# A change to a kernel

A Trainium2 kernel in raw Bass. Each change is traced through the code before it is run; then its result is given, and at the end why.

## The inputs

From the reference program:

~~~python
D_MODEL = 1024
BATCH = 1
SEQ = 256
DEPTH = 2
N_HEADS_A = 8
HEAD_DIM_A = 64
KV_LATENT = 256
IDX_HEADS = 8
IDX_DIM = 64
TOPK_MAX = 256
Q_BLOCK = 128
SSM_D_INNER = 1024
SSM_HEADS = 16
SSM_HEAD_DIM = SSM_D_INNER // SSM_HEADS
SSM_GROUPS = 2
SSM_STATE = 128
SSM_CONV = 4
SSM_CHUNK = 128
SC_WIDTH = D_MODEL
SC_CONV = 3
D_FF = -(-8 * D_MODEL // (3 * 256)) * 256
EPS = 1e-6
A_SIZES = (N_HEADS_A * HEAD_DIM_A, KV_LATENT, IDX_HEADS * IDX_DIM, IDX_DIM, IDX_HEADS)
B_SIZES = (SSM_D_INNER, SSM_D_INNER + 2 * SSM_GROUPS * SSM_STATE, SSM_HEADS)
D_IN_EVEN = sum(A_SIZES) + sum(B_SIZES)
D_OUT_EVEN = N_HEADS_A * HEAD_DIM_A + SSM_D_INNER
DEPTH_2 = 1
NORM_EPS = 1e-6
HG_HEADS = 4
HG_KDIM = 128
HG_VDIM = 128
HG_CHUNK = 64
HG_WIDTH = HG_HEADS * HG_KDIM
ATT_GROUPS = ((128, 1), (512, 4), (2048, 16))
ATT_N_GROUPS = 3
ATT_HEADS_PER_GROUP = 4
ATT_HEAD_DIM = 64
ATT_BLOCK = 128
ATT_WIDTH = ATT_N_GROUPS * ATT_HEADS_PER_GROUP * ATT_HEAD_DIM
PEER_HEADS = 8
def setup_inputs(seed=0):
    out = dict(first_inputs(seed))
    for name, value in second_inputs(seed + 1).items():
        if name != "x":
            out[name + "_2"] = value
    return out
def setup_inputs(seed=0):
    import zlib
    import numpy as np
    out = dict(_drawn_inputs(seed))
    spreads = {}
    factors = {'l0_kv_norm': 4.246,
     'l1_ffn_norm': 2.712,
     'norm1_g_2': 2.761,
     'hg_norm_g_2': 13.186,
     'hg_lb_logits_2': 43.493,
     'q_norm_g_2': 6.319,
     'k_norm_g_2': 25.147,
     'norm2_g_2': 24.288}
    for name, (base, spread) in spreads.items():
        noise = np.random.default_rng([zlib.crc32(name.encode()), seed]).standard_normal(out[name].shape)
        drawn = base * np.exp(spread * noise) if base else spread * noise
        out[name] = __import__('jax').numpy.asarray(drawn.astype(out[name].dtype))
    for name, factor in factors.items():
        out[name] = (out[name] * factor).astype(out[name].dtype)
    return out
~~~

## The kernel

This version passes the check below. Parts that the changes do not touch are left out, as marked.

~~~python
from contextlib import ExitStack
import concourse.bass as bass
import numpy as np
from concourse import mybir
ALU = mybir.AluOpType
ACT = mybir.ActivationFunctionType
AX = mybir.AxisListType
F32 = mybir.dt.float32
F32R = mybir.dt.float32r
U32 = mybir.dt.uint32
P = 128
S = 256
NT = S // P
D = 1024
KC = D // P
# ... lines 16 to 32 left out
PEER_H, PEER_K, NKEYS = 8, 16, 128
GATED = 56
EARLY = NKEYS - GATED
BUILD_ITERS = 2
BUILD_UNITS = GATED // BUILD_ITERS
PICKED = 32
T = S - PICKED
LANES = P // PICKED
FETCH = 3
GROUPS_OF_4 = T // 4
BUILD_GROUPS = GROUPS_OF_4 // BUILD_ITERS
assert BUILD_UNITS == BUILD_GROUPS
# ... lines 45 to 70 left out
class Phase:
    def __init__(self, name, iters, units, first):
        assert iters == 1 or units % SLOTS == 0
        self.name, self.iters, self.units, self.first = name, iters, units, first
# ... lines 75 to 79 left out
def stream_phases():
    out = [("l0_index", 1, 8),
           ("l0_feature", 1, 16),
           ("l0_z", 1, KC),
           ("l0_out", 1, 12)]
    out += pipeline_phases("ffn0", FC, 4, 2)
    out += pipeline_phases("sc", KC, 2, 3)
    out += pipeline_phases("ffn1", FC, 4, 2)
    out += [("l2_token", 1, KC + 2),
            ("l2_mix", 1, 24),
# ... lines 90 to 96 stand in the diff
        phases[name] = Phase(name, iters, units, first)
        first += iters * units
    return phases, first
PHASES, NUNITS = stream_phases()
def loop_turns(n, m, q):
    return len(range(q, n, m))
X_BANKS = (6, 7, 2, 3, 6, 7, 2, 3, 6, 7, 6, 7)
def bank_turns():
# ... lines 105 to 134 left out
    for n, name, chunks in ((1, "ffn0", FC), (2, "sc", KC), (3, "ffn1", FC)):
# ... lines 136 to 161 left out
    out += [(f"early{q}", 4 + q, EARLY // 4) for q in range(4)]
# ... lines 163 to 165 left out
    out += [(f"acc6_{k}", (4, 5, 0, 2, 3, 1, 7, 6)[k], 1) for k in range(8)]
    out += [(f"picked_rows{k}", (4, 0, 5, 2)[k], 1) for k in range(4)]
# ... lines 168 to 171 left out
    used, full, at = [0] * 8, [0] * 8, {}
    for name, bank, iters in bank_turns():
        at[name] = (bank, used[bank], full[bank])
# ... lines 175 to 179 left out
def build(nc, stream, x, vec, row, row2, kv_w, br_w, key_w, u_rows, v_rows, gain_row, spill, out):
# ... lines 181 to 185 left out
    with ctx:
# ... lines 187 to 301 left out
        G = arena[:, 0:NKEYS * T].rearrange("p (i t) -> p i t", t=T)
        copies = arena[:, NKEYS * T:NKEYS * T + D]
        fetched = arena[:, NKEYS * T + D:NKEYS * T + (1 + FETCH) * D].rearrange("p (b f) -> p b f", b=FETCH)
# ... lines 305 to 310 left out
        pick_rms = rows[:, 4 * PICKED:4 * PICKED + 1]
# ... lines 312 to 314 left out
        by_feature = G[:, GATED:GATED + KC, :]
# ... lines 316 to 336 left out
        def ev(name):
            if name not in events:
                events[name] = sem(name)
            return events[name]
        def number(phase, e, i=0, k=1, more=0):
# ... lines 342 to 346 left out
        def turn_of(phase, e, i=0, more=0):
# ... lines 348 to 350 left out
        def unit_in(phase, e, i=0):
# ... lines 352 to 356 left out
        def unit_used(phase, e, i=0):
# ... lines 358 to 360 left out
        def before_turn(name, i=0):
            bank, n, _ = TURNS[name]
            return bank_free[bank], i + n
        def fills(name):
            return bank_full[TURNS[name][0]], 1
        def full(name, i=0):
            bank, _, n = TURNS[name]
            return bank_full[bank], i + (n + 1)
        def frees(name):
            return bank_free[TURNS[name][0]], 1
        def read_out(name, i=0):
            bank, n, _ = TURNS[name]
            return bank_free[bank], i + (n + 1)
        def bank(name):
            return psum[TURNS[name][0]]
# ... lines 376 to 394 left out
        def over_chunks(eng, name, chunks, m, up, body, chain=None, per=0, second=None):
# ... lines 396 to 410 left out
            if second:
                second(f"{name}_tail", PHASES[f"{name}_tail"].units - 1, 0)
# ... lines 413 to 426 left out
        def _(sp):
            for t in range(NT):
                sp.dma_start(X[:, t, :], x[t * P:(t + 1) * P, :]).then_inc(ev("x_loaded"), 16)
            spill_late = []
            def copy_last_tokens():
                sp.wait_ge(ev("h_scaled"), 4)
                sp.dma_start(fetched[:, 0, :], gain_row.partition_broadcast(P)).then_inc(ev("copies_in"), 16)
                for g in range(LANES):
                    lanes = slice(g * PICKED, (g + 1) * PICKED)
                    sp.dma_start(copies[lanes, :], X[last_tokens, 1, :]).then_inc(ev("copies_in"), 16)
                    sp.dma_start(pick_rms[lanes, :], stat[last_tokens, 7:8]).then_inc(ev("copies_in"), 16)
            def spread_picks():
                sp.wait_ge(ev("pick_index"), 1)
                for g in range(LANES):
                    lanes = slice(g * PICKED, (g + 1) * PICKED)
                    sp.dma_start(pick_index[lanes, :], index_u[last_tokens, lanes]).then_inc(ev("pick_index_in"), 16)
                    sp.dma_start(pick_gate[lanes, :], SEL[last_tokens, 1, 2, lanes]).then_inc(ev("pick_gate_in"), 16)
            def spill_one(n):
                sp.wait_ge(*read_out(f"build{n % 3}", n // 3))
                sp.dma_start(spill[n], stage[:, n % STAGED, :]) \
                    .then_inc(ev(f"spilled{n % STAGED}"), 16)
            def back_one(n):
                sp.dma_start(back[:, n % BACK, :], spill[n]).then_inc(ev(f"back{n % BACK}_in"), 16)
            for p in PHASES.values():
                if p.iters == 1:
                    for e in range(p.units):
                        if p.first + e >= SLOTS:
                            sp.wait_ge(split[slot(p.name, e)], turn_of(p.name, e))
                        sp.dma_start(ring[:, slot(p.name, e), :], stream[p.first + e]) \
                            .then_inc(loaded[slot(p.name, e)], 16)
                    if p.name == "l0_index":
                        sp.dma_start(kvw, kv_w).then_inc(ev("kv_w_loaded"), 16)
                elif p.name == "peer_build":
                    for n in range(GATED):
                        i, e = n // BUILD_UNITS, n % BUILD_UNITS
                        sp.wait_ge(split[slot(p.name, e)], turn_of(p.name, e, i))
                        sp.dma_start(ring[:, slot(p.name, e), :], stream[p.first + n]) \
# ... lines 464 to 468 left out
                elif p.name == "peer_rest":
                    for n in range(GATED):
                        i, e = n // 4, n % 4
                        sp.wait_ge(split[slot(p.name, e)], turn_of(p.name, e, i))
                        sp.dma_start(ring[:, slot(p.name, e), :], stream[p.first + n]) \
                            .then_inc(loaded[slot(p.name, e)], 16)
                        if n > SLOTS and n - SLOTS + BACK - 1 < GATED:
                            sp.wait_ge(ev("reweighed"), n - SLOTS)
                            back_one(n - SLOTS + BACK - 1)
                elif p.name == "peer_late":
                    for n in range(EARLY):
                        i, e = n // 4, n % 4
                        sp.wait_ge(split[slot(p.name, e)], turn_of(p.name, e, i))
                        sp.dma_start(ring[:, slot(p.name, e), :], stream[p.first + n]) \
# ... lines 483 to 485 left out
                        if n == EARLY - BACK - 2:
                            for b in range(STAGED):
                                sp.wait_ge(ev(f"spilled{b}"), 16 * loop_turns(GATED, STAGED, b))
                            sp.wait_ge(*full("G3", GROUPS_OF_4 // 4 - 1))
                        if EARLY - BACK - 2 <= n < EARLY - 2:
                            back_one(n - (EARLY - BACK - 2))
                else:
                    with sp.Fori(0, p.iters) as i:
                        for e in range(p.units):
                            sp.wait_ge(split[slot(p.name, e)], turn_of(p.name, e, i))
# ... lines 496 to 508 stand in the diff
        @block.gpsimd
        def _(pool):
            chain = Chain(pool, pool_chain)
            chain(nc.gpsimd.memset(ones[:], 1.0))
# ... lines 513 to 537 left out
            def fetch(s):
                if s == 0:
                    pool.wait_ge(ev("copies_made"), 1)
                    pool.wait_ge(ev("pick_index_in"), 16 * LANES)
# ... lines 542 to 544 left out
                nc.gpsimd.indirect_dma_start(fetched[:, s % FETCH, :], None, (u_rows if s < PICKED else v_rows),
                                             bass.IndirectOffsetOnAxis(pick_index[:, k:k + 1], 0)) \
                    .then_inc(ev(f"fetched{s % FETCH}"), 16)
            def make_selector():
                pool.wait_ge(ev("copies_made"), 1)
                chain(nc.gpsimd.memset(selector[:], 0.0))
                into = selector[:, P - PICKED:P]
                for g in range(LANES):
                    chain(nc.gpsimd.tensor_tensor(into, into, ident[:, g * PICKED:(g + 1) * PICKED], ALU.add))
                pool.sem_inc(ev("selector_made"), 1)
            for p in PHASES.values():
                if p.name in ("peer_late", "peer_rest"):
                    continue
                if p.name == "peer_build":
                    begun = 0
                    for n in range(GATED):
                        split_unit(p.name, n % BUILD_UNITS, n // BUILD_UNITS)
# ... lines 562 to 565 left out
                        if n in FETCH_UNITS:
                            assert FETCH_UNITS[n] == begun
# ... lines 568 to 588 left out
        def _(pe):
            mm = nc.tensor.matmul
            def transposes(name, blocks):
# ... lines 592 to 594 left out
                last.then_inc(*fills(name))
# ... lines 596 to 673 left out
            def attention_step(name, i, n, logits, values):
                if i < n:
                    for bk, parts in enumerate(logits(i)):
# ... lines 677 to 679 left out
                        last.then_inc(*fills(f"{name}_s{i}_{bk}"))
# ... lines 681 to 686 left out
                if i >= 2:
# ... lines 688 to 694 left out
                    last.then_inc(*fills(f"{name}_o{i - 2}"))
            def mixer0():
# ... lines 697 to 708 left out
                def index_logits(j):
# ... lines 710 to 716 left out
                    last.then_inc(*fills(name))
                def keys_of_latents(j):
# ... lines 719 to 724 left out
                    last.then_inc(*fills(f"KT{j}"))
                def values_of_latents(t):
# ... lines 727 to 730 left out
                    last.then_inc(*fills(f"V{t}"))
# ... lines 732 to 750 left out
                def attend(i):
                    if i < HEAD_GROUPS:
# ... lines 753 to 761 left out
                        last.then_inc(*fills(f"dsa_s{i}"))
# ... lines 763 to 765 left out
                    if i >= 2:
# ... lines 767 to 779 left out
                        if heads[-1] == H_A - 1:
                            last.then_inc(*fills(name))
                def cumulated(i):
# ... lines 783 to 788 left out
                    last.then_inc(*fills(f"ab{i}"))
# ... lines 790 to 793 left out
                def diagonal(n):
# ... lines 795 to 805 left out
                    last.then_inc(*fills(f"yd{n}"))
                def chunk_state(g):
                    pe.wait_ge(ev("xe_ready"), g + 1)
                    pe.wait_ge(*before_turn(f"st{g}"))
                    mm(bank(f"st{g}")[:], BT[:, g * P:(g + 1) * P], XE[:, g * 512:(g + 1) * 512],
                       start=True, stop=True).then_inc(*fills(f"st{g}"))
                def carried(g):
                    pe.wait_ge(*read_out(f"st{g}"))
                    pe.wait_ge(*before_turn(f"yo{g}"))
                    mm(bank(f"yo{g}")[:], CV[:, 10 + g, P:2 * P], PREV[:, g, :], start=True,
                       stop=True).then_inc(*fills(f"yo{g}"))
# ... lines 817 to 819 left out
                for u in range(12):
# ... lines 821 to 824 left out
                    if u == 2:
# ... lines 826 to 831 left out
                        mm(bank("acs")[:, 32:48], ones[:], dts[:, 64:80], start=True, stop=True).then_inc(*fills("acs"))
# ... lines 833 to 835 left out
                    if u == 9:
# ... lines 837 to 841 left out
                        last.then_inc(*fills("cb"))
# ... lines 843 to 904 left out
            def spread_scale(n):
# ... lines 906 to 910 left out
                last.then_inc(*fills(f"rb{n}"))
# ... lines 912 to 949 left out
            def mixer2():
# ... lines 951 to 959 left out
                def same_residues():
                    pe.wait_ge(ev("residues"), 1)
                    for t in range(NT):
# ... lines 963 to 968 left out
                        last.then_inc(*fills(f"same{t}"))
                def key_sums():
                    for j in range(3):
                        pe.wait_ge(ev("qk_sq"), j + 1)
                        pe.wait_ge(*before_turn(f"nssk{j}"))
                        mm(bank(f"nssk{j}")[:], block64, RN[:, j * 512:(j + 1) * 512], start=True,
                           stop=True).then_inc(*fills(f"nssk{j}"))
                def query_sums():
# ... lines 977 to 984 left out
                    last.then_inc(*fills("ssqq"))
                def within():
                    pe.wait_ge(ev("hg_qk"), 1)
                    for j in range(2):
# ... lines 989 to 993 left out
                        last.then_inc(*fills(f"A{j}"))
# ... lines 995 to 999 left out
                def states():
                    for j in range(2):
                        pe.wait_ge(*read_out(f"ksT{j}"))
                    for n in range(3):
# ... lines 1004 to 1008 left out
                        last.then_inc(*fills(f"kv{n}"))
                def outputs(j):
# ... lines 1011 to 1025 left out
                    last.then_inc(*fills(f"ho{j}"))
                def output_sums(j):
                    pe.wait_ge(*read_out(f"ho{j}"))
                    pe.wait_ge(*before_turn(f"hss{j}"))
                    mm(bank(f"hss{j}")[:], ones[:], HT[:, j * 512:(j + 1) * 512], start=True,
                       stop=True).then_inc(*fills(f"hss{j}"))
# ... lines 1032 to 1073 left out
                def branch_a(j, halves=range(2)):
# ... lines 1075 to 1081 left out
                    if 1 in halves:
                        last.then_inc(*fills(f"bra{j}"))
                def branch_b(j):
# ... lines 1085 to 1090 left out
                    last.then_inc(*fills(f"brb{j}"))
# ... lines 1092 to 1118 left out
            def experts():
# ... lines 1120 to 1130 left out
                for j in range(8):
# ... lines 1132 to 1137 left out
                    last.then_inc(*fills(f"ps{j}"))
                for j in range(4):
                    pe.wait_ge(*read_out(f"hT6_{j}"))
                for phase, at in (("peer_early0", 0), ("peer_early1", PHASES["peer_early0"].iters)):
                    with pe.Fori(0, PHASES[phase].iters) as i:
                        for q in range(4):
                            pe.wait_ge(*before_turn(f"early{q}", i + at))
                            feature_apart(bank(f"early{q}"), phase, q, i, n=T)
# ... lines 1146 to 1150 left out
                def scatter(g, i):
# ... lines 1152 to 1158 left out
                    last.then_inc(*fills(name))
                for i in range(BUILD_ITERS):
                    for g in range(BUILD_GROUPS):
                        scatter(g, i)
                        c = i * BUILD_UNITS + g
                        pe.wait_ge(*before_turn(f"build{c % 3}", c // 3))
                        feature_apart(bank(f"build{c % 3}"), "peer_build", g, i, n=T)
                def late_unit(n):
                    phase, at = ("peer_late", n) if n < EARLY else ("peer_rest", n - EARLY)
                    pe.wait_ge(ev("late_act"), n + 1)
                    for half in range(2):
                        pe.wait_ge(*half_split(phase, at % 4, at // 4, half))
                        for c in range(4):
                            k = 4 * half + c
                            high, low = weights(phase, at % 4, half, slice(c * P, (c + 1) * P))
                            dst = bank(f"acc6_{k}")
                            if n == 0:
                                pe.wait_ge(*before_turn(f"acc6_{k}"))
                            mm(dst[:, 0:2 * T], high, A2[:, :, n % 2, 0:T], start=n == 0, stop=False,
                               skip_group_check=True)
                            last = mm(dst[:, 0:T], low, A_hi[:, n % 2, 0:T], start=False, stop=n == NKEYS - 1,
                                      skip_group_check=True)
                            if n == NKEYS - 1:
                                last.then_inc(ev("features_summed"), 1)
                        if n < NKEYS - 1:
                            last.then_inc(halves_used, 1)
                for n in range(NKEYS):
                    late_unit(n)
                pe.wait_ge(ev("selector_made"), 1)
                pe.wait_ge(ev("pick_used"), 2 * PICKED)
# ... lines 1189 to 1206 stand in the diff
            ffn(1, "ffn0")
            norm(2)
            short_conv()
            norm(3)
# ... lines 1211 to 1216 left out
        def _(act):
            A = nc.scalar.activation
            chain = Chain(act, scalar_chain)
            def round_unit(phase, e, i=0, halves=range(2)):
                act.wait_ge(*unit_in(phase, e, i))
                for k in halves:
                    if not isinstance(i, int) or 2 * (PHASES[phase].first + e) + k >= HSLOTS:
                        act.wait_ge(halves_used, number(phase, e, i, 2, k + 1 - HSLOTS))
                    A(w_hi[:, half_slot(phase, e, k), :], ring[:, slot(phase, e), k * HALF:(k + 1) * HALF],
                      ACT.Copy).then_inc(rounded, 1)
            def follow(phase, e, i=0, halves=range(2)):
                at = PHASES[phase].first + e + AHEAD + (i * PHASES[phase].units if isinstance(i, int) else 0)
# ... lines 1229 to 1233 left out
            def scale_on_diagonal(n):
                act.wait_ge(ev("inverse_rms"), NTH[n] + 1)
                for t in range(NT):
                    ins = A(diag[:, t * P:(t + 1) * P], ident[:], ACT.Copy, scale=stat[:, 6 + t:7 + t])
                ins.then_inc(ev("diag"), 1)
            def high(n, gain, parts=range(4)):
                for j in parts:
                    act.wait_ge(*full(f"hT{n}_{j}"))
                    A(h_hi[:, 2 * j, :], bank(f"hT{n}_{j}")[:, 0:S], ACT.Copy, scale=vcol(gain, 2 * j))
                    A(h_hi[:, 2 * j + 1, :], bank(f"hT{n}_{j}")[:, S:2 * S], ACT.Copy,
# ... lines 1244 to 1269 left out
            def attention_step(name, i, lg, pt, widths):
# ... lines 1271 to 1275 left out
                if 1 <= i <= n:
                    w = widths[i - 1]
                    for bk in range((w + 511) // 512):
                        act.wait_ge(*full(f"{name}_pT{i - 1}_{bk}"))
                        w1 = min(512, w - 512 * bk)
                        A(pt[:, (i - 1) % 2, 512 * bk:512 * bk + w1], bank(f"{name}_pT{i - 1}_{bk}")[:, 0:w1],
                          ACT.Copy).then_inc(*frees(f"{name}_pT{i - 1}_{bk}"))
            def mixer0():
# ... lines 1284 to 1286 left out
                def index_queries(j):
                    act.wait_ge(*unit_used("l0_index", 2 * j + 1))
                    A(F0[:, 2 * j - 1:2 * j + 1, :], bank(f"idx{j}")[:].rearrange("p (c t) -> p c t", t=S),
                      ACT.Copy).then_inc(*frees(f"idx{j}"))
                def queries(j):
                    act.wait_ge(*unit_used("l0_feature", 2 * j + 1))
                    A(F0[:, 5 + 2 * j:7 + 2 * j, :], bank(f"q{j}")[:].rearrange("p (c t) -> p c t", t=S),
                      ACT.Copy).then_inc(*frees(f"q{j}"))
# ... lines 1295 to 1325 left out
                A(CT.rearrange("p c t -> p (c t)"), bank("cT")[:], ACT.Copy).then_inc(*frees("cT"))
# ... lines 1327 to 1329 left out
                for m in range(2):
                    act.wait_ge(*full(f"KT{m}"))
                    A(KT[:, 2 * m:2 * m + 2, :], bank(f"KT{m}")[:].rearrange("p (c t) -> p c t", t=S),
                      ACT.Copy).then_inc(*frees(f"KT{m}"))
                relu(4)
                relu(5)
                for t in range(NT):
                    act.wait_ge(*full(f"V{t}"))
                    A(V0[:, t, :], bank(f"V{t}")[:], ACT.Copy).then_inc(*frees(f"V{t}"))
                def attend(i):
                    if 1 <= i <= HEAD_GROUPS:
                        act.wait_ge(*full(f"dsa_pT{i - 1}"))
                        A(PT0[:, (i - 1) % 2, :], bank(f"dsa_pT{i - 1}")[:], ACT.Copy).then_inc(*frees(f"dsa_pT{i - 1}"))
# ... lines 1343 to 1358 left out
                for u in range(12):
# ... lines 1360 to 1362 left out
                    if u == 9:
                        act.wait_ge(*full("BT"))
                        A(BT, bank("BT")[:, 0:2 * P], ACT.Copy).then_inc(*frees("BT"))
# ... lines 1366 to 1377 left out
                def state_copied(g):
                    act.wait_ge(*full(f"st{g}"))
                    A(PREV[:, g, :], bank(f"st{g}")[:], ACT.Copy).then_inc(*frees(f"st{g}"))
                for k in range(KC):
# ... lines 1382 to 1395 left out
                    if k == 5:
                        act.wait_ge(*full("oT0"))
                        A(A_hi[:], bank("oT0")[:].rearrange("p (c t) -> p c t", t=S), ACT.Copy).then_inc(ev("oT_high"), 1)
                    if k == 6:
                        decay(6)
                def gate(n):
                    t, h = n // 2, n % 2
                    act.wait_ge(*unit_used("l0_z", KC - 1))
# ... lines 1404 to 1431 left out
                A(h_hi[:, 2:4, :], bank("oT1")[:].rearrange("p (c t) -> p c t", t=S), ACT.Copy).then_inc(ev("oT_high"), 1)
# ... lines 1433 to 1449 left out
            def ffn(n, name):
                def body(phase, e, q, turn, i, j):
# ... lines 1452 to 1455 left out
                    for k, part in enumerate(("gate", "up")):
# ... lines 1457 to 1459 left out
                        A(LOW[:, q % 2, k, :], bank(f"{name}_{part}{q % 2}")[:, S:2 * S],
                          ACT.Copy).then_inc(ev(f"{name}_low"), 1)
# ... lines 1462 to 1477 left out
            def mixer2():
# ... lines 1479 to 1481 left out
                for k in range(4):
                    act.wait_ge(*unit_used("l2_token", KC - 1))
                    A(VT[:, k // 2, (k % 2) * 512:(k % 2 + 1) * 512], bank(f"tok_{k}")[:],
                      ACT.Copy, scale=stat[:, 6 + k // 2:7 + k // 2]).then_inc(*frees(f"tok_{k}"))
                    if k == 1:
                        follow("l2_token", KC)
                act.wait_ge(*unit_used("l2_token", KC + 1))
# ... lines 1489 to 1494 left out
                def mix_used(p):
# ... lines 1496 to 1509 left out
                    elif p < 10:
# ... lines 1511 to 1513 left out
                        act.sem_inc(ev("qk_sq"), 1)
                    else:
                        A(to, to, ACT.Silu).then_inc(ev("mix_silu"), 1)
                def recurrent(p):
# ... lines 1518 to 1525 left out
                    if p == 8:
                        for j in range(2):
                            act.wait_ge(*full(f"ksT{j}"))
                            A(KST[:, 4 * j:4 * j + 4, :], bank(f"ksT{j}")[:].rearrange("p (n f) -> p n f", f=P),
                              ACT.Copy).then_inc(*frees(f"ksT{j}"))
# ... lines 1531 to 1554 left out
                def recurrent_out(j):
                    act.wait_ge(*full(f"ho{j}"))
                    A(HT[:, j * 512:(j + 1) * 512], bank(f"ho{j}")[:], ACT.Square)
                    A(HG[:, j * 512:(j + 1) * 512], bank(f"ho{j}")[:], ACT.Copy).then_inc(*frees(f"ho{j}"))
# ... lines 1559 to 1579 left out
                A(YBT.rearrange("p c t -> p (c t)"), bank("ybT")[:], ACT.Copy).then_inc(*frees("ybT"))
# ... lines 1581 to 1584 left out
            def experts():
                for i in range(2):
                    for q in range(2):
# ... lines 1588 to 1591 left out
                        A(QP[:, bass.ds(i * 4 + 2 * q, 2), :], bank(f"pq{q}")[:].rearrange("p (c t) -> p c t", t=S),
                          ACT.Copy).then_inc(*frees(f"pq{q}"))
# ... lines 1594 to 1596 left out
                for j in range(8):
                    if j < 4:
                        act.wait_ge(ev("h_scaled"), j + 1)
                        A(h_hi[:, 2 * j:2 * j + 2, :], bank(f"hT6_{j}")[:].rearrange("p (c t) -> p c t", t=S),
                          ACT.Copy).then_inc(ev("scaled_high"), 1)
                    act.wait_ge(*full(f"ps{j}"))
                    h0 = 4 * (j % 4 // 2)
                    A(PS[:, j // 4, h0:h0 + 4, j % 2, :], bank(f"ps{j}")[:].rearrange("p (h c) -> p h c", c=NKEYS),
                      ACT.Copy).then_inc(*frees(f"ps{j}"))
                def activated(u):
                    act.wait_ge(ev("early_sum"), u + 1)
                    A(chunk(GATED + u), bank(f"early{u % 4}")[:, 0:T], ACT.Gelu).then_inc(*frees(f"early{u % 4}"))
                before_last = 4 * PHASES["peer_early0"].iters
                for u in range(EARLY):
                    phase, at = ("peer_early0", u) if u < before_last else ("peer_early1", u - before_last)
                    follow(phase, at % 4, at // 4)
                    act.wait_ge(*unit_used(phase, at % 4, at // 4))
                    A(chunk(GATED + u), bank(f"early{u % 4}")[:, T:2 * T], ACT.Copy).then_inc(ev("early_low"), 1)
                    if u >= 1:
                        activated(u - 1)
                    for t, after in enumerate((32, 58)):
# ... lines 1618 to 1621 left out
                    if u == before_last:
                        for t in range(NT):
                            act.wait_ge(*full(f"sel{t}"))
                            A(selT[:, :, t * P:(t + 1) * P],
                              bank(f"sel{t}")[:, 0:3 * P].rearrange("p (w t) -> p w t", w=3),
                              ACT.Copy).then_inc(*frees(f"sel{t}"))
                activated(EARLY - 1)
                def staged(c):
                    act.wait_ge(ev("build_sum"), c + 1)
                    A(stage[:, c % STAGED, :], bank(f"build{c % 3}")[:, 0:T],
                      ACT.Gelu).then_inc(*frees(f"build{c % 3}"))
                act.wait_ge(ev("pick_index_in"), 16 * LANES)
                act.wait_ge(ev("pick_gate_in"), 16 * LANES)
                for n in range(GROUPS_OF_4):
                    i, g = n // BUILD_GROUPS, n % BUILD_GROUPS
                    act.wait_ge(*full(f"G{n % 4}", n // 4))
                    A(G[:, 0:GATED, 4 * n:4 * n + 4],
                      bank(f"G{n % 4}")[:].rearrange("p (t k) -> p k t", t=4)[:, 0:GATED, :],
                      ACT.Copy).then_inc(ev("gates_copied"), 1)
                    follow("peer_build", g, i)
                    if n == GATED - 1:
                        for q in range(4):
                            act.wait_ge(*read_out(f"G{q}", GROUPS_OF_4 // 4 - 1))
                        A(A_hi[:, 0, 0:T], G[:, GATED, :], ACT.Copy).then_inc(ev("late_high"), 1)
                    if n >= STAGED:
                        act.wait_ge(ev(f"spilled{n % STAGED}"), 16 * (n // STAGED))
                    act.wait_ge(*unit_used("peer_build", g, i))
                    A(stage[:, n % STAGED, :], bank(f"build{n % 3}")[:, T:2 * T], ACT.Copy).then_inc(ev("build_low"), 1)
# ... lines 1650 to 1652 left out
                def late_half(n, half):
                    if n < NKEYS:
                        phase, at = ("peer_late", n) if n < EARLY else ("peer_rest", n - EARLY)
                        round_unit(phase, at % 4, at // 4, (half,))
                def late_step(n):
                    phase, at = ("peer_late", n) if n < EARLY else ("peer_rest", n - EARLY)
                    nxt = n + 1
                    act.wait_ge(*(unit_used(phase, at % 4 - 1, at // 4) if at else
                                  unit_used("peer_build", BUILD_UNITS - 1, BUILD_ITERS - 1) if n == 0 else
                                  unit_used("peer_late", 3, EARLY // 4 - 1)))
                    if nxt >= EARLY:
                        act.wait_ge(ev("reweighed"), nxt - EARLY + 1)
                    A(A_hi[:, nxt % 2, 0:T], chunk(GATED + nxt if nxt < EARLY else nxt - EARLY),
                      ACT.Copy).then_inc(ev("late_high"), 1)
                    if n:
                        late_half(n + 1, 1)
                    late_half(n + 2, 0)
                for n in range(NKEYS - 1):
                    late_step(n)
# ... lines 1672 to 1677 stand in the diff
            act.wait_ge(ev("vecs_loaded"), 16)
            high(0, "attn_norm", (0,))
            round_unit("l0_index", 0, 0, (0,))
            high(0, "attn_norm", (1,))
# ... lines 1682 to 1699 left out
        def _(dve):
# ... lines 1701 to 2078 left out
            def mixer2():
# ... lines 2080 to 2104 left out
                def mix_scaled(p):
# ... lines 2106 to 2108 left out
                    dve.sem_inc(ev("mix_scaled"), 1)
# ... lines 2110 to 2192 left out
                for i in range(NT * 4 + 2):
# ... lines 2194 to 2197 left out
                    if i < 2:
# ... lines 2199 to 2202 left out
                        dve.sem_inc(ev("hss_ms"), 1)
# ... lines 2204 to 2228 left out
                        recurrent_gated(j + 2)
                add_to_residual(5, "l2_out", 7)
            def experts():
                chain(V.tensor_copy(iota16, iota128[:, 0:16]))
# ... lines 2233 to 2239 stand in the diff
                        V.tensor_tensor(hidden, hidden, chunk(GATED + u), ALU.add).then_inc(ev("early_sum"), 1)
                        emitted.append(u)
                for t in range(NT):
                    for h in range(PEER_H):
                        for k in range(2):
# ... lines 2245 to 2253 left out
                            summed_early(1)
# ... lines 2255 to 2260 left out
                        summed_early(1)
# ... lines 2262 to 2268 left out
                    half = slice(t * 256, (t + 1) * 256)
                    chain(V.tensor_copy(IF[:, t, :, :, :].rearrange("p h k c -> p (h k c)"),
                                        I16[:, half].bitcast(U32)))
                    chain(V.tensor_scalar(PU2[:, 0, :].bitcast(U32), PU[:, t, :].bitcast(U32), 4, None,
# ... lines 2273 to 2283 stand in the diff
                            chosen = psum[n % 3][:].rearrange("p (f a) -> p f a", a=16)
                            chain(V.tensor_tensor(chosen, places[:, k, 32 * n:32 * n + 32].unsqueeze(2)
                                                  .broadcast_to([P, 32, 16]),
                                                  iota16.unsqueeze(1).broadcast_to([P, 32, 16]), ALU.is_equal))
# ... lines 2288 to 2291 left out
                            summed_early(1)
                for t in range(NT):
                    dve.wait_ge(ev("top_exp"), t + 1)
                    chain(V.tensor_reduce(PF[:, 0, 0:PEER_H], TS[:, t, :, :], AX.X, ALU.add))
                    chain(V.reciprocal(PF[:, 1, 0:PEER_H], PF[:, 0, 0:PEER_H]))
                    V.tensor_tensor(SEL[:, t, 2, :].rearrange("p (h c) -> p h c", h=PEER_H), TS[:, t, :, :],
                                    PF[:, 1, 0:PEER_H].unsqueeze(2).broadcast_to([P, PEER_H, 16]),
                                    ALU.mult).then_inc(ev("chosen"), 1)
# ... lines 2300 to 2313 stand in the diff
                    if s == 0:
                        dve.wait_ge(ev("copies_made"), 1)
                    if s == PICKED:
                        dve.wait_ge(ev("pick_gelu"), 1)
                        dve.wait_ge(ev("pick_gate_in"), 16 * LANES)
                        chain(V.tensor_tensor(pick_weight, pick_act, pick_gate, ALU.mult))
                    dve.wait_ge(ev(f"fetched{s % FETCH}"), 16 * (s // FETCH + 1))
                    if s < PICKED:
                        ins = V.scalar_tensor_tensor(b, b, 1.0, copies, ALU.mult, ALU.mult,
# ... lines 2323 to 2331 left out
                def one_hots(n):
# ... lines 2333 to 2338 left out
                    second = selT[:, 1, 4 * n:4 * n + 4]
                    V.tensor_tensor(OH2[:, n % 2, :, :], iota.unsqueeze(1).broadcast_to([P, 4, P]),
                                    second.unsqueeze(2).broadcast_to([P, 4, P]),
# ... lines 2342 to 2348 left out
                                    ALU.mult).then_inc(*frees(name))
                def summed_build(n):
                    i, g = n // BUILD_GROUPS, n % BUILD_GROUPS
                    dve.wait_ge(*unit_used("peer_build", g, i))
                    dve.wait_ge(ev("build_low"), n + 1)
# ... lines 2354 to 2361 stand in the diff
                    summed_build(n - 2)
                    if n in PICK_GROUPS:
                        pick(PICK_GROUPS.index(n))
                V.memset(mx8[:], 0.0).then_inc(*frees("iota"))
                weigh(GROUPS_OF_4 - 2)
# ... lines 2367 to 2377 left out
                def low(n):
                    dve.wait_ge(ev("late_high"), n + 1)
                    V.tensor_tensor(A_lo[:, n % 2, 0:T], chunk(GATED + n if n < EARLY else n - EARLY),
                                    A_hi[:, n % 2, 0:T].bitcast(F32), ALU.subtract).then_inc(ev("late_act"), 1)
# ... lines 2382 to 2385 left out
                last = PHASES["peer_build"].iters - 1
                for k in range(2):
                    dve.wait_ge(*half_split("peer_build", BUILD_UNITS - 1, last, k))
# ... lines 2389 to 2392 left out
                def split_late(n, half):
                    if n < NKEYS:
                        phase, at = ("peer_late", n) if n < EARLY else ("peer_rest", n - EARLY)
                        split_unit(phase, at % 4, at // 4, (half,))
                for n in range(NKEYS):
# ... lines 2398 to 2401 left out
                    if n in (EARLY - 4, EARLY - 3):
                        reweigh(n + 4 - EARLY)
                    if n >= EARLY and n - EARLY + 2 < GATED:
                        reweigh(n - EARLY + 2)
                    if n in PICK_UNITS:
# ... lines 2407 to 2425 stand in the diff
            norm_late(0, "attn_norm", 1)
            mixer0()
            norm_late(1, "ffn0_norm", 2)
            ffn(1, "ffn0")
            norm_late(2, "conv_norm", 3)
# ... lines 2431 to 2438 left out
def _features(w):
    n = w.shape[1] // P
    return w.reshape(KC, P, n, P).transpose(2, 1, 0, 3).reshape(n, P, UNIT)
# ... lines 2442 to 2453 left out
def _columns(v):
    return v.reshape(-1, P).T
def _layout(a):
# ... lines 2457 to 2470 left out
    pu = a["peer_u_2"][0].reshape(P, NKEYS, KC, P).transpose(1, 3, 2, 0).reshape(NKEYS, P, UNIT)
    pv = a["peer_v_2"][0].reshape(P, NKEYS, D).transpose(1, 0, 2)
    small = np.concatenate([iw, dt, np.zeros((D, P - NSMALL), np.float32)], axis=1)
    stream = np.concatenate([
# ... lines 2475 to 2478 left out
        _pipelined([np.stack([gate_c[j], v[j], gate_b[j]]) for j in range(KC)], _rows(a["l1_out_w"])),
# ... lines 2480 to 2484 left out
    assert len(stream) == NUNITS, (len(stream), NUNITS)
# ... lines 2486 to 2498 left out
def kernel(**inputs):
# ... lines 2500 to 2505 left out
    spill = nc.dram_tensor("spill", (GATED, P, T), F32, kind="Internal").ap()
# ... lines 2507 to 2510 left out
~~~

## The check

Each version is built for the chip and then run in the instruction-level simulator with its race detector on. The run must end, and the outputs must be finite and agree with the reference within bounds. A version can fail by a data race, a semaphore race, a deadlock, NaN or inf, wrong values, a read of memory that it has not written, or a refusal by the build. The simulator fills memory that was never written with NaN and refuses most reads of bytes that still belong to an earlier tile.

## Change 1, to the kernel above

~~~diff
--- before.py
+++ after.py
@@ -90,7 +90,7 @@
             ("l2_gates", 1, 16),
             ("l2_out", 1, 8),
             ("peer_q", 2, 4)]
-    out += [("peer_early0", EARLY // 4 - 2, 4), ("peer_early1", 2, 4), ("peer_build", BUILD_ITERS, BUILD_UNITS),
+    out += [("peer_early0", EARLY // 4 - 1, 4), ("peer_early1", 1, 4), ("peer_build", BUILD_ITERS, BUILD_UNITS),
             ("peer_late", EARLY // 4, 4), ("peer_rest", GATED // 4, 4)]
     phases, first = {}, 0
     for name, iters, units in out:
@@ -496,13 +496,13 @@
                             sp.dma_start(ring[:, slot(p.name, e), :],
                                          stream[bass.ds(i * p.units + (p.first + e), 1), :, :]
                                          .rearrange("u p f -> p (u f)")).then_inc(loaded[slot(p.name, e)], 16)
-                    if p.name == "peer_early0":
-                        copy_last_tokens()
-                    if p.name == "peer_early1":
-                        spread_picks()
-            for k in (0, 2, 1, 3):
+                if p.name == "peer_early0":
+                    copy_last_tokens()
+                if p.name == "peer_early1":
+                    spread_picks()
+            for n, k in enumerate((0, 2, 1, 3)):
                 t, h = k // 2, k % 2
-                sp.wait_ge(*read_out(f"picked_rows{k}"))
+                sp.wait_ge(ev("rows_added"), n + 1)
                 sp.dma_start(out[t * P:(t + 1) * P, h * HALF:(h + 1) * HALF],
                              X[:, t, h * HALF:(h + 1) * HALF]).then_inc(stored, 16)
             sp.wait_ge(stored, 16 * 4)
@@ -1189,18 +1189,17 @@
                 for half in range(2):
                     cols = slice(half * HALF, (half + 1) * HALF)
                     first, second = f"picked_rows{half}", f"picked_rows{2 + half}"
-                    pe.wait_ge(*before_turn(second))
+                    pe.wait_ge(ev("by_feature"), 2 * half + 2)
                     mm(bank(second)[:], selector[:], expert_sum[:, cols], start=True, stop=False, skip_group_check=True)
-                    pe.wait_ge(*before_turn(first))
                     for c in range(4):
                         k, at = 4 * half + c, slice(c * P, (c + 1) * P)
                         pe.wait_ge(ev("by_feature"), k + 1)
                         last = nc.tensor.transpose(bank(first)[:, at], by_feature[:, k, 0:P], ident[:])
                         if c == 3:
-                            last.then_inc(*fills(first))
+                            last.then_inc(ev("rows_in_bank"), 1)
                         last = mm(bank(second)[0:T - P, at], by_feature[:, k, P:T], ident[:], start=False, stop=c == 3,
                                   skip_group_check=True)
-                    last.then_inc(*fills(second))
+                    last.then_inc(ev("rows_in_bank"), 1)
             norm(0)
             mixer0()
             norm(1)
@@ -1672,6 +1671,9 @@
                     if n == PICK_UNITS[PICKED - 21] + 1:
                         act.wait_ge(ev("pick_used"), PICKED)
                         A(pick_act, pick_act, ACT.Gelu).then_inc(ev("pick_gelu"), 1)
+                for k in range(KC):
+                    act.wait_ge(ev("features_summed"), k + 1)
+                    A(by_feature[:, k, :], bank(f"acc6_{k}")[:, 0:T], ACT.Copy).then_inc(ev("features_copied"), 1)
             act.dma_start(vecs[:], vec).then_inc(ev("vecs_loaded"), 16)
             act.wait_ge(ev("ident_made"), 1)
             chain(A(att[:, 0:1], ones[:, 0:1], ACT.Sqrt))
@@ -2233,7 +2235,7 @@
                 emitted = []
                 def summed_early(n):
                     for u in range(len(emitted), min(len(emitted) + n, EARLY)):
-                        phase, at = ("peer_early0", 0) if u < EARLY - 8 else ("peer_early1", EARLY - 8)
+                        phase, at = ("peer_early0", 0) if u < EARLY - 4 else ("peer_early1", EARLY - 4)
                         dve.wait_ge(*unit_used(phase, u % 4, (u - at) // 4))
                         dve.wait_ge(ev("early_low"), u + 1)
                         hidden = bank(f"early{u % 4}")[:, 0:T]
@@ -2273,11 +2275,13 @@
                                           ALU.logical_shift_right))
                     chain(V.tensor_scalar(PU2[:, 1, :].bitcast(U32), PU[:, t, :].bitcast(U32), 15, None,
                                           ALU.bitwise_and))
+                    summed_early(1)
                     for n in range(4, 8):
                         dve.wait_ge(*read_out(f"ps{n}"))
                     places = psum[3][:, 0:256].rearrange("p (k f) -> p k f", k=2)
                     chain(V.tensor_copy(places.rearrange("p k f -> p (k f)"),
                                         PU2.rearrange("p k f -> p (k f)").bitcast(U32)))
+                    summed_early(1)
                     for k in range(2):
                         for n in range(4):
                             two = slice(2 * n, 2 * n + 2)
@@ -2300,14 +2304,11 @@
                     dve.wait_ge(ev("chosen"), t + 1)
                 chain(V.scalar_tensor_tensor(index_f, SEL[:, 1, 0, :], float(NKEYS), SEL[:, 1, 1, :], ALU.mult, ALU.add))
                 V.tensor_copy(index_u, index_f).then_inc(ev("pick_index"), 1)
-                summed_early(EARLY - 8 - len(emitted))
+                assert len(emitted) == EARLY - 4
                 for t in range(NT):
                     dve.wait_ge(*read_out(f"sel{t}"))
                 iota = bank("iota")[:, 0:P]
                 chain(V.tensor_copy(iota, iota128[:]))
-                dve.wait_ge(ev("copies_in"), 16 * (1 + 2 * LANES))
-                V.scalar_tensor_tensor(copies, copies, pick_rms, fetched[:, 0, :], ALU.mult,
-                                       ALU.mult).then_inc(ev("copies_made"), 1)
                 def pick(s):
                     b = fetched[:, s % FETCH, :]
                     k = s % PICKED
@@ -2354,8 +2355,13 @@
                     hidden = bank(f"build{n % 3}")[:, 0:T]
                     V.tensor_tensor(hidden, hidden, stage[:, n % STAGED, :], ALU.add).then_inc(ev("build_sum"), 1)
                 one_hots(0)
+                summed_early(1)
                 one_hots(1)
-                summed_early(8)
+                summed_early(1)
+                dve.wait_ge(ev("copies_in"), 16 * (1 + 2 * LANES))
+                V.scalar_tensor_tensor(copies, copies, pick_rms, fetched[:, 0, :], ALU.mult,
+                                       ALU.mult).then_inc(ev("copies_made"), 1)
+                summed_early(2)
                 for n in range(2, GROUPS_OF_4):
                     one_hots(n)
                     weigh(n - 2)
@@ -2407,19 +2413,14 @@
                         pick(20 + PICK_UNITS.index(n))
                     split_late(n + 2, 0)
                 for k in range(KC):
-                    dve.wait_ge(ev("features_summed"), k + 1)
-                    b = bank(f"acc6_{k}")
-                    V.tensor_copy(by_feature[:, k, :], b[:, 0:T]).then_inc(ev("features_copied"), 1)
                     dve.wait_ge(ev("features_copied"), k + 1)
-                    V.tensor_tensor(by_feature[:, k, :], by_feature[:, k, :], b[:, T:2 * T],
-                                    ALU.add).then_inc(*frees(f"acc6_{k}"))
-                    dve.wait_ge(*read_out(f"acc6_{k}"))
-                    dve.sem_inc(ev("by_feature"), 1)
-                for k in (0, 2, 1, 3):
+                    V.tensor_tensor(by_feature[:, k, :], by_feature[:, k, :], bank(f"acc6_{k}")[:, T:2 * T],
+                                    ALU.add).then_inc(ev("by_feature"), 1)
+                for n, k in enumerate((0, 2, 1, 3)):
                     t, cols = k // 2, slice(k % 2 * HALF, (k % 2 + 1) * HALF)
-                    dve.wait_ge(*full(f"picked_rows{k}"))
+                    dve.wait_ge(ev("rows_in_bank"), n + 1)
                     V.tensor_tensor(X[:, t, cols], X[:, t, cols], bank(f"picked_rows{k}")[:],
-                                    ALU.add).then_inc(*frees(f"picked_rows{k}"))
+                                    ALU.add).then_inc(ev("rows_added"), 1)
             dve.wait_ge(ev("vecs_loaded"), 16)
             final = vecs[:, VEC["final_norm"][0]:VEC["final_norm"][1]]
             chain(V.tensor_tensor(final, final, vecs[:, VEC["norm1"][0]:VEC["norm1"][1]], ALU.mult))
~~~

### Trace

1. Hunks in order.
 - Phases: `peer_early0` goes from 16 to 17 iterations and `peer_early1` from 2 to 1 (EARLY = 72, EARLY//4 = 18).
 - SP: the two hooks move out of the `else` branch. The final stores wait on `rows_added`, not `read_out(picked_rows)`.
 - PE tail: `before_turn` and `fills` give way to `by_feature` and `rows_in_bank`.
 - ACT: a new loop copies `acc6_k` columns 0:T into `by_feature`.
 - DVE: the `summed_early` boundary becomes 68, with two new calls per `t`. An assert replaces a catch-up call, `copies_made` moves later, and the last eight sums become four spread ones. The tail drops its copy and uses `rows_in_bank` and `rows_added`.

2. Stream shape. `assert iters == 1 or units % SLOTS == 0` holds: `peer_early1` has iters 1, and `peer_early0` keeps 4 units. Units total 17·4 + 4 = 72 as before, so later `first` values do not move.
 - Does SP still load `peer_early1`? It takes the `p.iters == 1` branch: four units, each waiting on `split[...]`.
 - The hooks would have been skipped inside the `else`. At the new indentation they run after whichever branch was taken, once each, since the names are unique.

3. PE early loops. `at` is `PHASES["peer_early0"].iters` = 17, so `before_turn(f"early{q}", i + at)` uses turns 0..16 and then 17. That matches `EARLY // 4` = 18 turns. The second `pe.Fori(0, 1)` passes a loop variable for a one-trip phase; the bodies of `number` and `feature_apart` are left out. The printed callers only need `i` in sums.

4. Does the assert `len(emitted) == EARLY - 4` hold? The call in the body of `for k` gives 2·8·2 = 32. The call in the body of `for h` gives 16. The call inside the `k`, `n` loops gives 2·2·4 = 16. That makes 64, which is the old EARLY - 8. Two new calls for each of two `t` add 4, giving 68 = 72 - 4. Guards in left-out lines cannot be seen, but the old structure agrees with 64.

5. Unit mapping. For u = 67 the phase is `peer_early0`, e = 3, i = 16. For u = 68 it is `peer_early1`, e = 0, i = (68-68)//4 = 0. For u = 71, e = 3, i = 0. ACT computes `before_last` = 4·17 = 68, the same boundary.

6. Can the added sums block ACT and DVE on each other? ACT has pauses at u = 32 and u = 58 whose waits are left out; they presumably need the top values of each `t`.
 - DVE has emitted 24 sums after the first `h` loops. After t = 0 it has 24 + 2 + 8 = 34, and after the second `h` loops 58.
 - The 58th sum is u = 57 and needs `early_low` at 58, which ACT supplies at u = 57, before its pause at 58.
 - The new pair for t = 1 are u = 58 and 59. The first needs `early_low` 59, issued at u = 58 ahead of the pause. The second needs ACT past the pause, which depends on values produced before these calls. No circle appears.
 - The first new call of t = 0 is u = 24, far below 32.

7. Around `sel`. The 68 sums need `early_low` 68, which ACT gives at u = 67 without waiting for `sel`.
 - PE unit 67 needs turn 15 of its bank freed by `activated(63)`, available after sum 64.
 - DVE then raises `chosen`. PE's transposes of `sel` are in left-out lines; the old ordering could only work with them between the two loops.
 - ACT at u = 68 waits for unit 68, writes `early_low` 69, runs `activated(67)` on sum 68, and copies `sel{t}`. DVE passes `read_out(sel)`.
 - `summed_early(1)` after `one_hots(0)` has `early_low` 69. The next is u = 69, and ACT's `activated(68)` has sum 69. The last two are 70 and 71, so `activated(EARLY - 1)` gets 72.

8. `copies_made` moved. `copies_in` needs 16·(1+8) = 144: one gain DMA, four copies, four rms. SP issues all of them after unit 67, waiting only on `h_scaled` 4.
 - Does anything that DVE needs first depend on `copies_made`? `fetch(0)` waits for it, but only inside `peer_build`, after Pool has split the `peer_early1` units needed by sums 69 and 70. The call place of `make_selector` is left out.
 - Data: the first `pick` waits on `copies_made`, and `fetch(0)` overwrites `fetched[:, 0]` only after it. The full 144 is waited for before the read, which the Trainium skill's page on DMA requires.

9. DVE neighbours of new calls. Each added sum touches only `bank(early)` 4..7 and chunk(GATED+u). `PU2` and `places` (psum[3]) are written through `chain`, and the next reader is also behind `chain` ops. The removed `summed_early(8)` is fully replaced: 1+1+2 on top of 68.

10. ACT tail. PE raises `features_summed` at n = 127, k = 0..7 in order, so count k+1 names bank `acc6_k`; the skill's TensorE page says matmuls complete in program order.
 - ACT writes `by_feature[:, k, :]`, chunks 56..63. Their last readers are ACT's `A_hi` copies and DVE's `low(n)` for n = 0..7. PE waited `late_act` n+1, which follows both, before the sums. Ordered.
 - Bank use: ACT reads (4,5,0,2,3,1,7,6)[k] while PE writes later banks.
 - DVE waits `features_copied` k+1, then reads columns T:2T of that same bank; ACT has left it. One PSUM input and one SBUF input, with an SBUF output, is legal.

11. PE reuse of banks without `before_turn`. Half 0: `picked_rows2` is bank 5 = `acc6_1`, and `picked_rows0` is bank 4 = `acc6_0`. The wait `by_feature` 2 comes from DVE's adds of k = 0 and 1, which end the reads of both banks. Half 1: banks 2 and 0 are `acc6_3` and `acc6_2`, and the wait is 4. Both halves close exactly. The increment is attached to the add itself, so it signals completion.
 - The group in bank 5 opens with start=True; transposes into bank 4 clear bits of bank 4 only, so the partial sum survives.

12. Row counters. PE increments in order rows0, rows2, rows1, rows3. DVE walks (0, 2, 1, 3) with waits 1..4, and SP walks the same order on `rows_added` 1..4. Columns agree: k//2 is the token tile and k%2 the half. While DVE reads bank 4 at count 1, PE writes bank 5.
 - Later uses of these banks' `bank_free` or `bank_full` counts: none in the printed lines after the tail. `before_turn(acc6_k)` at n = 0 relies on earlier frees only.

13. Weighing. Every removed wait has a counterpart. The riskiest new access is PE's overwrite of banks 5 and 4, closed by `pe.wait_ge(ev("by_feature"), 2 * half + 2)`. Remaining doubt lies in unseen users of the one-trip phase and in the call place of `make_selector`. The forecast is that the version passes.

Verdict before the run: it passes the check (chance of passing: 84 in 100).

### Result

The version passed the check.

## Why change 1 passed

A near version deadlocked:

~~~text
DeadlockException: Deadlock detected!
simulate(): machine quiescent with 38 timeline(s) still parked — deadlock:
  core 0 I-13683: parked on SemWait { wait: SyncWait { sync_type: semaphore, id: 157, ant_name: Some("pick_index_in"), wait_mode: sem_ge_imm, wait_value: Some(64), wait_reg: None }, receive_overhead_ns: 4 }
  core 0 I-17858: parked on SemWait { wait: SyncWait { sync_type: semaphore, id: 236, ant_name: Some("gates_copied"), wait_mode: sem_ge_imm, wait_value: Some(1), wait_reg: None }, receive_overhead_ns: 7 }
[cut]
~~~

From that version to this one:

~~~diff
--- before.py
+++ after.py
@@ -497,8 +497,8 @@
                                          stream[bass.ds(i * p.units + (p.first + e), 1), :, :]
                                          .rearrange("u p f -> p (u f)")).then_inc(loaded[slot(p.name, e)], 16)
-                    if p.name == "peer_early0":
-                        copy_last_tokens()
-                    if p.name == "peer_early1":
-                        spread_picks()
+                if p.name == "peer_early0":
+                    copy_last_tokens()
+                if p.name == "peer_early1":
+                    spread_picks()
             for n, k in enumerate((0, 2, 1, 3)):
                 t, h = k // 2, k % 2
~~~

The change makes `("peer_early1", 1, 4)` a one-trip phase. SP's loop sends every phase with `p.iters == 1` into the first branch, so code inside the `else` no longer runs for it. The near version kept both hooks there. `copy_last_tokens()` still ran, since `peer_early0` has 17 iterations, but `spread_picks()` was never emitted.

Its DMAs into `pick_index` are the printed increments of `pick_index_in`, four of 16. The message shows a `pick_index_in` wait parked at 64, which is `16 * LANES`. That waiter is likely ACT's `act.wait_ge(ev("pick_index_in"), 16 * LANES)` or Pool's in `fetch`. ACT's wait stands ahead of the loop that raises `gates_copied`, so the second printed wait, for 1, is likely its consequence. The rule, from the code and the message, is that a wait whose increments are never issued stays parked.

This version puts `if p.name == "peer_early1":` outside the branch, so the four index DMAs are issued once. Before the change, two iterations put `peer_early1` in the `else`, which protected it.

The rewritten tail holds too. PE overwrites banks 5 and 4 after `pe.wait_ge(ev("by_feature"), 2 * half + 2)`, and DVE's adds signal that count once their reads of `acc6_1` and `acc6_0` end.

On a chip. No chip run of this version is shown, and a pass in the simulator leaves that open.

The trace in hindsight. The forecast was right. Step 2 decided it: a one-iteration phase takes the first branch, and the hooks now stand after either branch. One clause there is false: "The hooks would have been skipped inside the `else`". Only `spread_picks()` would have been; `peer_early0` has 17 iterations and keeps `copy_last_tokens()`. Steps 4 and 6 leaned on left-out lines: the guards around `summed_early`, and what ACT waits for at 32 and 58. Step 7 inferred where the `sel` transposes stand, and step 8 left the call place of `make_selector` open. The pass settles the count of 68 at the assert and shows no deadlock in the simulator from these; the build and the simulator also accepted the one-trip `pe.Fori`. The counts of 144 for `copies_in` and of banks 4, 5, 0 and 2 recount correctly.

To carry over. When a phase's iteration count drops to 1 and the issuing loop branches on that count, check that every hook hung on the phase's name is still reached, and that each semaphore the hook raises still meets its waits.
